# A change to a kernel

A Trainium2 kernel in raw Bass. Each change is traced through the code before it is run; then its result is given, and at the end why.

## The inputs

From the reference program:

~~~python
D_MODEL = 1024
BATCH = 1
SEQ = 512
DEPTH = 1
N_MEM = 256
D_MIX = D_MODEL
D_HYENA = D_MIX // 2
HYENA_GROUPS = 8
HYENA_ORDER = 2
D_MLSTM = D_MIX - D_HYENA
MLSTM_HEADS = 4
MLSTM_HEAD_DIM = D_MLSTM // MLSTM_HEADS
MLSTM_CHUNK = 64
FILTER_BANDS = 16
FILTER_EMB = 1 + 2 * FILTER_BANDS
FILTER_HIDDEN = 64
FILTER_DIRS = 2
FILTER_CH = HYENA_ORDER * FILTER_DIRS * D_HYENA
FILTER_OUT_SCALE = 0.05
DECAY_TARGET = 1e-2
SHORT_DECAY_PCT = 0.3
LONG_DECAY_PCT = 1.5
XATTN_HEADS = 4
XATTN_HEAD_DIM = D_MODEL // XATTN_HEADS
D_FF = 4 * D_MODEL
EPS = 1e-6
HY_COLS = (HYENA_ORDER + 1) * D_HYENA
ML_QK_COLS = 2 * D_MLSTM
ML_GATE_COLS = 4 * MLSTM_HEADS
D_IN_PROJ = HY_COLS + ML_QK_COLS + 2 * D_MLSTM + ML_GATE_COLS
CHUNK = 64
CONV_WIDTH = D_MODEL
CONV_GROUPS = 16
CONV_K = 3
LRU_WIDTH = D_MODEL
LRU_HEADS = 16
LRU_HEAD_DIM = LRU_WIDTH // LRU_HEADS
LRU_CONV_K = 4
LRU_C = 8.0
D_FF_2 = ((-(-8 * D_MODEL // 3)) + 255) // 256 * 256
RMS_EPS = 1e-6
def setup_inputs(seed=0):
    out = dict(first_inputs(seed))
    for name, value in second_inputs(seed + 1).items():
        if name != "x":
            out[name + "_2"] = value
    return out
def setup_inputs(seed=0):
    import zlib
    import numpy as np
    out = dict(_drawn_inputs(seed))
    spreads = {}
    factors = {'hy_filt_freq1': 8.0,
     'hy_filt_freq2': 8.0,
     'hy_norm_g': 4.124,
     'ml_conv_b': 4.245,
     'ml_norm_g': 3.862,
     'norm_x_g': 8.0,
     'norm_mem_g': 8.0,
     'norm_ff_g': 2.793,
     'lru_ba_2': 24.096,
     'lru_bx_2': 8.0,
     'gate_bias_2': 8.0,
     'ln2_g_2': 4.804}
    for name, (base, spread) in spreads.items():
        noise = np.random.default_rng([zlib.crc32(name.encode()), seed]).standard_normal(out[name].shape)
        drawn = base * np.exp(spread * noise) if base else spread * noise
        out[name] = jnp.asarray(drawn.astype(out[name].dtype))
    for name, factor in factors.items():
        out[name] = (out[name] * factor).astype(out[name].dtype)
    return out
~~~

## The kernel

This version passes the check below. Parts that the changes do not touch are left out, as marked.

~~~python
import math
from contextlib import ExitStack
import numpy as np
import concourse.bass as bass
from concourse import mybir
F32 = mybir.dt.float32
F32R = mybir.dt.float32r
ALU = mybir.AluOpType
ACT = mybir.ActivationFunctionType
AX = mybir.AxisListType
P = 128
T = 512
TT = T // P
HALF = T // 2
D = 1024
KT = D // P
MEM = 256
EPS = 1e-6
RING = 4
# ... lines 20 to 29 left out
S_WOUT = S_HY + 2 * N_HY
# ... lines 31 to 70 left out
KB = 1024
# ... lines 72 to 76 left out
class Chain:
    def __init__(self, eng, sem):
        self.eng, self.sem, self.n, self.off = eng, sem, 0, 0
    def add(self, ins):
        ins.then_inc(self.sem, 1)
        self.n += 1
    def sync(self):
        self.eng.wait_ge(self.sem, self.off + self.n)
# ... lines 85 to 102 left out
def build(nc, A, out):
    ctx = ExitStack()
    with ctx:
        def at(name, cols, offset, dt=F32):
            return nc.alloc_sbuf_tensor_at("m_" + name, [P, cols], dt, offset=SBUF0 + offset)
        def sem(name):
            return ctx.enter_context(nc.semaphore(name))
# ... lines 110 to 113 left out
        XH = at("XH", KT * T, 64 * KB, F32R)
        XL = at("XL", KT * T, 80 * KB, F32R)
# ... lines 116 to 129 left out
        TM = at("TM", 16 * T, 96 * KB)
# ... lines 131 to 142 left out
        sel = at("sel", 4 * P, 192 * KB + 3584)
        ZH = at("ZH", TT * T, 136 * KB + 128, F32R)
        ZL = at("ZL", TT * T, 144 * KB + 128, F32R)
        QH = at("QH", 8 * T, 120 * KB, F32R)
        QL = at("QL", 8 * T, 32 * KB, F32R)
        skip = at("skip", 2 * T, 192 * KB + 3584)
        qs = at("qs", 4 * T, 64 * KB)
        x_res = at("x_res", KT * T, 136 * KB + 128)
        ftmp = at("ftmp", 2 * T, 188 * KB + 128)
        memf = at("memf", KT * MEM, 152 * KB)
        mem_sq = at("mem_sq", KT * MEM, 64 * KB)
        NH = at("NH", KT * MEM, 160 * KB, F32R)
        NL = at("NL", KT * MEM, 168 * KB, F32R)
        K = at("K", KT * MEM, 48 * KB)
# ... lines 157 to 163 stand in the diff
        AL = at("AL", KT * T, 112 * KB, F32R)
        BH = at("BH", KT * T, 128 * KB, F32R)
        BL = at("BL", KT * T, 144 * KB, F32R)
        uH = at("uH", T, 160 * KB, F32R)
        uL = at("uL", T, 162 * KB, F32R)
        pX = at("pX", T + 3, 164 * KB)
        pA = at("pA", T + 2, 167 * KB)
        t2 = [at(f"t2_{i}", T, (170 + 2 * i) * KB) for i in range(11)]
        e0 = at("e0", T, 192 * KB + 3584)
        e1 = at("e1", T, 192 * KB + 5632)
        small = 192 * KB
        const = at("const", NCOL + 4 * P, small + 256)
        sums = at("sums", 16, small + 256 + (NCOL + 4 * P) * 4)
        ident = const[:, NCOL:NCOL + P]
# ... lines 178 to 180 left out
        s0 = at("s0", T, small + 9760)
        s1 = at("s1", T, small + 11808)
# ... lines 183 to 188 left out
        ps = ctx.enter_context(nc.psum_tensor("ps", [P, 8, T], F32))
        def tile(buf, k):
            return buf[:, k * T:(k + 1) * T]
        def tap(kind, half, k):
            n = (kind * 2 + half) * 2 * TT + k
# ... lines 194 to 196 left out
        def f(ap):
            return ap.bitcast(F32)
# ... lines 199 to 239 left out
        g_cols = sem("g_cols")
        g_colsv = sem("g_colsv")
        m_qk = sem("m_qk")
        m_row = sem("m_row")
        m_arg = sem("m_arg")
        m_exp = sem("m_exp")
        m_w = sem("m_w")
        m_out = sem("m_out")
        m_outused = sem("m_outused")
        m_o = sem("m_o")
        m_sums = sem("m_sums")
        n_inv = sem("n_inv")
        n_root = sem("n_root")
# ... lines 253 to 258 stand in the diff
        q_hi = sem("q_hi")
        p_ready = sem("p_ready")
        p_last = sem("p_last")
        sq_in = sem("sq_in")
        sq_out = sem("sq_out")
        mix_hi = sem("mix_hi")
        i_used = sem("i_used")
        mem_ready = sem("mem_ready")
        mem_sqr = sem("mem_sqr")
        mem_col = sem("mem_col")
        s_done = sem("s_done")
        s_max = sem("s_max")
        s_exp = sem("s_exp")
        s_prob = sem("s_prob")
        s_t = sem("s_t")
        s_tcopy = sem("s_tcopy")
        s_o = sem("s_o")
# ... lines 276 to 294 left out
        def causal(n):
            d, j = n // TT % 2, n % TT
            return slice(0, (j + 1) * P) if d else slice(j * P, T)
# ... lines 298 to 326 left out
        def _(pool):
            def low(slot):
                c = slice(slot * STRIP, (slot + 1) * STRIP)
                nc.gpsimd.tensor_tensor(w_lo[:, c], raw[:, c], f(w_hi[:, c]), ALU.subtract).then_inc(lo_ready, 1)
# ... lines 331 to 341 left out
            for o in range(2):
                for j in range(TT - 1):
                    pool.wait_ge(q_hi, o * TT + j + 1)
                    b = (j % 2) * 2
                    nc.gpsimd.tensor_tensor(QL[:, 2 * j * T:(2 * j + 2) * T], qs[:, b * T:(b + 2) * T],
                                            f(QH[:, 2 * j * T:(2 * j + 2) * T]), ALU.subtract).then_inc(p_ready, 1)
# ... lines 348 to 351 left out
        def _(pe):
            def three(dst, slot, k, xh, xl, first, last):
                c = slice(slot * STRIP + k * P, slot * STRIP + (k + 1) * P)
# ... lines 355 to 357 left out
            def strip(n, slot, bank, xh, xl, kt=KT, taken=None, needs=None, counts=None, width=T):
# ... lines 359 to 363 left out
                for k in range(kt):
                    if counts is not None:
                        pe.wait_ge(counts[0], counts[1] + (k + 1))
                    mm = three(ps[:, bank, 0:width], slot, k, xh[:, k * width:(k + 1) * width],
                               xl[:, k * width:(k + 1) * width], k == 0, k == kt - 1)
                mm.then_inc(pe_done, 1)
# ... lines 370 to 380 left out
            for n in range(N_KV):
# ... lines 382 to 384 left out
                elif n % 2:
# ... lines 386 to 390 left out
                    for mt in range(2):
                        for k in range(KT):
                            a = slice(k * MEM + mt * P, k * MEM + (mt + 1) * P)
                            dst = ps[:, bank, mt * 2 * P:(mt + 1) * 2 * P]
                            pe.matmul(dst, NH[:, a], both[0][:, :, k, :], start=(k == 0), stop=False)
                            pe.matmul(dst, NH[:, a], both[1][:, :, k, :], start=False, stop=False)
                            mm = pe.matmul(dst, NL[:, a], both[0][:, :, k, :], start=False, stop=(k == KT - 1))
                    mm.then_inc(pe_done, 2)
                if n == 0:
                    pe.wait_ge(mem_sqr, 1)
                    for k in range(KT):
                        mm = pe.matmul(ps[:, 7, 0:MEM], ones, mem_sq[:, k * MEM:(k + 1) * MEM],
                                       start=(k == 0), stop=(k == KT - 1))
                    mm.then_inc(norm_all, 1)
# ... lines 405 to 407 left out
                if n == 3:
                    pe.wait_ge(norm_rstd, 1)
                    for mt in range(2):
                        mm = pe.matmul(ps[:, 6, mt:mt + 1], rstd[0:1, mt * P:(mt + 1) * P], ones[0:1, 0:1],
                                       start=True, stop=True)
                    mm.then_inc(mem_col, 1)
                if n in TAPS_AFTER:
# ... lines 415 to 421 left out
                    for g in range(4):
                        mm = pe.matmul(ps[:, 4 + g, :], hid[0:64, tt * P:(tt + 1) * P],
                                       w3[0:64, g * T:(g + 1) * T], start=True, stop=True)
                    mm.then_inc(f_tap, 1)
            pe.wait_ge(evac, E_SPEC)
            pe.wait_ge(f_pair, 2 * TT)
            for s in range(N_SPEC):
# ... lines 429 to 432 left out
                for part in range(2 if s < 4 else 1):
                    for o in range(2):
                        for k in range(TT):
                            mm = three(ps[:, (s % 2) * 4 + part * 2 + o, :], n % RING, part * TT + k,
                                       tap(part, 0, o * TT + k), tap(part, 1, o * TT + k), k == 0, k == TT - 1)
                mm.then_inc(pe_done, 1)
# ... lines 439 to 441 left out
            def transposed(bank, b):
                for tt in range(TT):
                    mm = pe.transpose(ps[:, bank, tt * P:(tt + 1) * P], cbuf[:, b * T + tt * P:b * T + (tt + 1) * P],
                                      ident)
                return mm
# ... lines 447 to 465 left out
            def blocks(first, end):
                for b in range(first, end):
# ... lines 468 to 474 left out
                    mm = three(ps[:, 2 + m % 2, :], n % RING, k, tile(XH, k), tile(XL, k), k == 0, k == KT - 1)
                    if k == KT - 1:
                        mm.then_inc(pe_done, 1)
            blocks(0, BLOCKS_FIRST)
            pe.wait_ge(g_rows, 1)
            for q, src in enumerate((gA, gE)):
                if q:
                    pe.wait_ge(g_em, 1)
                for d in range(2):
                    for tt in range(TT):
                        c = q * 32 + (d * TT + tt) * 4
                        mm = pe.transpose(ps[:, 7, c:c + 4], src[0:4, d * T + tt * P:d * T + (tt + 1) * P],
                                          ident[0:4, 0:4])
            mm.then_inc(g_cols, 1)
# ... lines 489 to 496 left out
            def outputs(unit):
# ... lines 498 to 503 left out
                for tt in range(TT):
                    js = range(tt, TT) if d else range(tt + 1)
                    for j in js:
                        v = (hd * TT + j) * (P + 1)
                        mm = pe.matmul(ps[:, 6 + tt // 2, (tt % 2) * 256:(tt % 2) * 256 + P + 1],
                                       weights(unit * TT + j, tt), VX[:, v:v + P + 1],
                                       start=(j == js[0]), stop=(j == js[-1]))
                mm.then_inc(m_out, 1)
# ... lines 512 to 526 left out
            def back(first, tiles, count0):
                for q in range(4):
# ... lines 529 to 531 left out
                    for tt in range(TT):
                        c = (first + q) * T + tt * P
                        mm = pe.transpose(ps[:, b, tt * P:(tt + 1) * P], TM[:, c:c + P], ident)
                    mm.then_inc(y_back, 1)
            for o in range(2):
                pe.wait_ge(z_ready, 2 * (o + 1))
                if o == 0:
                    pe.wait_ge(m_w, STEPS)
                    pe.wait_ge(evac, E_HY)
                for q, (kind, j) in enumerate(HY_ORDER):
                    n = S_HY + o * N_HY + (2 if kind == "I" else 0) + j // 2
                    pe.wait_ge(lo_ready, n + 1)
                    if o == 0 and q == 2:
                        pe.wait_ge(y_ready, 1)
                        back(12, 4, 0)
                    b = (j % 2) * 2
                    if kind == "F":
                        if o or j >= 2:
                            pe.wait_ge(evac, E_HY + o * TT + j - 1)
                        for part in range(2):
# ... lines 552 to 558 stand in the diff
                            pe.wait_ge(p_ready, o * (TT - 1) + j + 1)
                        else:
                            pe.wait_ge(p_last, o + 1)
                        if j == 0:
                            pe.wait_ge(mixed, 4)
                            if o:
                                pe.wait_ge(i_used, TT)
                        for part in range(2):
                            half = (part + j // 2) % 2
                            for k in range(2):
                                mm = three(ps[:, 4 + half * 2 + k, :], n % RING, b * 2 + part * 2 + k,
                                           tile(QH, 2 * j + part), tile(QL, 2 * j + part), j == 0, j == 3)
                        if j % 2:
                            mm.then_inc(pe_done, 1)
# ... lines 573 to 579 left out
            for u in range(4):
                for k in range(4):
                    if u == 0:
                        pe.wait_ge(mixed, 4 + k + 1)
                    mm = three(ps[:, u, :], (S_WOUT + u) % RING, k, tile(XH, k), tile(XL, k), False, k == 3)
                mm.then_inc(pe_done, 1)
            for u in range(4, N_SQ):
                strip(S_WOUT + u, (S_WOUT + u) % RING, u - 4, XH, XL, taken=E_WOUT + u - 3)
            square(S_WQ, E_WQ, YH, YL, (x_ready, KT), second=2)
            def scores(hd):
                if hd == 0:
                    pe.wait_ge(evac, E_WQ + 2)
                elif hd == 1:
                    pe.wait_ge(evac, E_XO)
                else:
                    pe.wait_ge(s_exp, TT * (hd - 1))
                for tt in range(TT):
                    for dt in range(2):
                        c = 2 * hd + dt
                        mm = pe.matmul(ps[:, (1 - hd % 2) * 6 + tt // 2, (tt % 2) * MEM:(tt % 2 + 1) * MEM],
# ... lines 600 to 608 stand in the diff
                for mt in range(2):
                    for tt in range(TT):
# ... lines 611 to 627 stand in the diff
                    first = isinstance(c, int) and i == 0 and u == 0
                    strip(c * 16 + i * 4 + (S_FF + u), (S_FF + u) % RING, u, YH, YL,
                          taken=c * 16 + i * 4 + (E_FF + u - 3), counts=(x_ready, 2 * KT) if first else None)
                    if first:
                        norm(3)
            def ff_down(c):
                with pe.Fori(0, 2) as i:
                    for u in range(4):
                        strip(c * 16 + i * 4 + (S_FF + 8 + u), (S_FF + u) % RING, u, FH, FL,
                              taken=c * 16 + i * 4 + (E_FF + 8 + u - 3), counts=(hidden, c * 8) if u == 0 else None)
            ff_up(0, 0)
            ff_up(0, 1)
            ff_down(0)
            with pe.Fori(1, 4) as c:
# ... lines 642 to 644 left out
            def in_turn(i):
                for v in range(2):
                    for u in range(6):
# ... lines 648 to 660 left out
                        for g in range(2):
                            mm = three(ps[:, 4 + g, :], s, g, uH[:], uL[:], True, True)
                        mm.then_inc(pe_done, 1)
# ... lines 664 to 666 left out
            with pe.Fori(0, KT) as m:
                for u, (xh, xl) in enumerate(((XH, XL), (AH, AL), (XH, XL), (BH, BL))):
# ... lines 669 to 690 left out
        def _(act):
            def high(n, slot, count):
                act.wait_ge(landed[slot], count * 16)
                c = slice(slot * STRIP, (slot + 1) * STRIP)
                act.activation(w_hi[:, c], raw[:, c], ACT.Copy).then_inc(hi_ready, 1)
# ... lines 696 to 702 left out
            def root(n, dst=rstd):
                act.wait_ge(norm_inv, n + 1)
                c = slice(0, MEM if n == 0 else T)
                act.activation(dst[:, c], s0[:, c], ACT.Sqrt).then_inc(norm_rstd, 1)
# ... lines 707 to 729 left out
            for q in range(2 * TT):
                tt, o = divmod(q, 2)
                act.wait_ge(f_sd, q + 1)
                for kind in range(2):
                    ins = act.activation(tap(kind, 0, o * TT + tt), tile(sd[q % 2], kind), ACT.Copy)
                    if kind:
                        ins.then_inc(f_hi, 1)
                    else:
                        ins.then_inc(achain, 1)
# ... lines 739 to 744 left out
            for s in range(N_SPEC):
                ahead(S_SPEC + s)
                act.wait_ge(pe_done, S_SPEC + s + 1)
                for part in range(2 if s < 4 else 1):
                    for o in range(2):
                        dst = HB[:, o * T:(o + 1) * T] if s == 4 else tile((Hc, Hs)[part], o * TT + s)
                        ins = act.activation(dst, ps[:, (s % 2) * 4 + part * 2 + o, :], ACT.Copy)
                        if o == 1 and (part == 1 or s == 4):
                            ins.then_inc(evac, 1)
                        else:
                            ins.then_inc(achain, 1)
# ... lines 756 to 758 left out
            for u in range(N_VO):
                ahead(S_VO + u)
                act.wait_ge(t_done, u + 1)
                if u < 4:
                    vx = VX[:, u * TT * (P + 1):(u + 1) * TT * (P + 1)].rearrange("p (a c) -> p a c", a=TT)[:, :, 0:P]
                    act.activation(vx, ps[:, 4 + u % 2, :].rearrange("p (a c) -> p a c", a=TT), ACT.Copy
# ... lines 765 to 783 left out
            def keep(m):
                act.wait_ge(z_turned, m + 1)
                act.activation(tile(TM, m), ps[:, 4, :], ACT.Copy).then_inc(z_kept, 1)
            def out_squares(hd):
                act.wait_ge(m_o, hd + 1)
                squared = tile(QK, hd) if hd < 3 else tile(qs, 0)
                for tt in range(TT):
                    c = slice((12 + hd) * T + tt * P, (12 + hd) * T + (tt + 1) * P)
                    act.activation(squared[:, tt * P:(tt + 1) * P], TM[:, c], ACT.Square,
                                   accum_out=sums[:, hd * TT + tt:hd * TT + tt + 1]).then_inc(m_sums, 1)
            ahead(S_Z + 1)
            keep(0)
            ahead(S_Z + 2)
            keep(1)
            act.wait_ge(g_cols, 1)
            for n in range(STEPS):
                act.wait_ge(m_arg, n + 1)
                e = (s0, s1)[n % 2][:, causal(n)]
                act.activation(e, e, ACT.Exp).then_inc(m_exp, 1)
                if n > 2 * TT and n % (2 * TT) == 4:
                    out_squares(n // (2 * TT) - 1)
                for m in range(2, N_Z):
                    if m > 2 and first_step(m * KT + 1) == n - 1:
# ... lines 807 to 818 stand in the diff
            for q in range(4):
                act.wait_ge(y_back, q + 1)
                act.activation(tile(XH, 4 + q), ps[:, 6 + q % 2, :], ACT.Copy, scale=col("ml_g", q)
                               ).then_inc(mix_hi, 1)
            def product_high(o, j):
                act.wait_ge(q_sum, o * TT + j + 1)
                b = (j % 2) * 2
                act.activation(QH[:, 2 * j * T:(2 * j + 2) * T], qs[:, b * T:(b + 2) * T], ACT.Copy
                               ).then_inc(q_hi, 1)
            for o in range(2):
                n = S_HY + o * N_HY
                if o:
                    act.wait_ge(pe_done, n)
                product_high(o, 0)
                product_high(o, 1)
                ahead(n + 1)
                product_high(o, 2)
                product_high(o, 3)
                ahead(n + 2)
                if o:
                    act.dma_start(x_res[:].rearrange("p (k t) -> p k t", k=KT), A["x"].rearrange("k p t -> p k t")
# ... lines 840 to 845 stand in the diff
                    act.activation(tile(qs, tt), TM[:, 0:4 * T].rearrange("p (j t c) -> p j t c", j=4, t=TT)[:, :, tt, :],
                                   ACT.Square).then_inc(sq_out, 1)
            act.wait_ge(n_inv, 2)
            act.activation(misc[:, 0:32], misc[:, 32:64], ACT.Sqrt).then_inc(n_root, 1)
            for q in range(4):
                act.wait_ge(y_back, 4 + q + 1)
                b = 6 + q % 2
                act.activation(XH[:, q * T:q * T + HALF], ps[:, b, 0:HALF], ACT.Copy, scale=col("hy_g", q)
                               ).then_inc(achain, 1)
                act.activation(XH[:, q * T + HALF:(q + 1) * T], ps[:, b, T - 1:HALF - 1:-1], ACT.Copy,
                               scale=col("hy_g", q)).then_inc(mix_hi, 1)
            for u in range(1, N_SQ):
                ahead(S_WOUT + u)
            root(2)
            squares(S_WQ, N_SQ // 4)
            def exps(hd):
                b = hd % 2
                act.wait_ge(s_max, hd + 1)
                if hd >= 2:
                    act.wait_ge(s_t, hd - 1)
                for tt in range(TT):
                    c = b * TT * MEM + tt * MEM
                    act.activation(PR[:, c:c + MEM], ps[:, (1 - b) * 6 + tt // 2, (tt % 2) * MEM:(tt % 2 + 1) * MEM],
                                   ACT.Exp, bias=misc[:, b * 16 + 4 + tt:b * 16 + 5 + tt], scale=1.0 / 16,
                                   accum_out=misc[:, b * 16 + 8 + tt:b * 16 + 9 + tt]).then_inc(s_exp, 1)
            exps(0)
# ... lines 872 to 878 stand in the diff
            root(3)
            act.wait_ge(sp_in, 1)
            act.activation(misc[:, 8:16], misc[:, 0:8], ACT.Exp, scale=-1.0).then_inc(sp_exp, 1)
            squares(S_FF, N_FF // 4)
            def lru_turn(i):
                for v in range(2):
                    for u in range(6):
                        if isinstance(i, int):
                            ahead(S_IN + i * 12 + v * 6 + u)
                            if v == 0 and u == 1:
                                root(4)
                        else:
                            ahead_in(i, 12, S_IN + v * 6 + u)
                        if u == 2:
# ... lines 893 to 899 left out
                        if u == 4:
                            act.wait_ge(lru_q, i * 2 + (v + 1))
                            act.activation(t2[10][:], s0[:], ACT.Sqrt).then_inc(lru_r, 1)
# ... lines 903 to 909 left out
            with act.Fori(0, KT) as m:
                for u in range(4):
                    ahead_in(m, 4, S_MG + u)
                    if u % 2 == 0:
                        act.wait_ge(mg_in, m * 2 + (u // 2 + 1))
                        act.activation((s0, s1)[u // 2][:], (s0, s1)[u // 2][:], ACT.Sigmoid).then_inc(mg_sig, 1)
# ... lines 916 to 918 left out
            for n, size in enumerate(FFN_CHUNKS):
# ... lines 920 to 935 left out
        def _(dve):
            ch = Chain(dve, dchain)
            def split(dh, dl, src, scale, done, n_done=1):
                ch.add(dve.tensor_scalar(dh, src, scale, None, ALU.mult))
                ch.sync()
                dve.scalar_tensor_tensor(dl, src, scale, f(dh), ALU.mult, ALU.subtract).then_inc(done, 1)
            def norm_start(n):
                dve.wait_ge(norm_all, n + 1)
                ch.add(dve.tensor_scalar(s1[:], ps[:, 7, :], 1.0 / D, EPS, ALU.mult, ALU.add))
                ch.sync()
                dve.reciprocal(s0[:], s1[:]).then_inc(norm_inv, 1)
# ... lines 947 to 949 left out
            def add_squares(src, to=acc):
                ch.add(dve.tensor_tensor(s1[:], src, src, ALU.mult))
                ch.sync()
                ch.add(dve.tensor_tensor(to[:], to[:], s1[:], ALU.add))
# ... lines 954 to 958 left out
            def argument(n):
                dve.wait_ge(f_hid, n + 1)
                a, r = s0[0:64, :], s1[0:64, :]
# ... lines 962 to 967 left out
                ch.add(dve.tensor_scalar(r, r, MAGIC, None, ALU.subtract))
# ... lines 969 to 975 left out
            def sums_and_differences(tt):
                dve.wait_ge(f_tap, tt + 1)
                for o in range(2):
# ... lines 979 to 982 left out
                    ch.add(dve.tensor_tensor(s0[:], ps[:, b, :], dec, ALU.mult))
                    bw = dve.scalar_tensor_tensor(s1[:], ps[:, b + 1, :], col("not0", tt), dec, ALU.mult, ALU.mult)
# ... lines 985 to 992 left out
                    ch.add(dve.tensor_tensor(tile(sd[q % 2], 0), s0[:], s1[:], ALU.add))
                    dve.tensor_tensor(tile(sd[q % 2], 1), s0[:], s1[:], ALU.subtract).then_inc(f_sd, 1)
# ... lines 995 to 997 left out
            def low_taps(q):
# ... lines 999 to 1001 left out
                ch.add(dve.tensor_tensor(tap(0, 1, k), tile(sd[q % 2], 0), f(tap(0, 0, k)), ALU.subtract))
                dve.tensor_tensor(tap(1, 1, k), tile(sd[q % 2], 1), f(tap(1, 0, k)), ALU.subtract).then_inc(f_pair, 1)
# ... lines 1004 to 1006 left out
            for k in range(KT):
                c = slice(k * MEM, (k + 1) * MEM)
# ... lines 1009 to 1013 left out
            ch.add(dve.tensor_scalar(s1[:, 0:MEM], ps[:, 7, 0:MEM], 1.0 / D, EPS, ALU.mult, ALU.add))
            ch.sync()
            dve.reciprocal(s0[:, 0:MEM], s1[:, 0:MEM]).then_inc(norm_inv, 1)
            dve.wait_ge(norm_rstd, 1)
            for n in range(N_KV):
# ... lines 1019 to 1022 left out
                else:
                    p, mt = divmod(n - 8, 2)
                    dve.tensor_scalar(V[:, mt * D + p * 2 * P:mt * D + (p + 1) * 2 * P],
                                      ps[:, p, mt * 2 * P:(mt + 1) * 2 * P], misc[:, mt:mt + 1], None, ALU.mult
# ... lines 1027 to 1057 left out
            with ch.loop(N_QK // 4, 8) as i:
                for u in range(4):
# ... lines 1060 to 1063 left out
                    ch.add(dve.tensor_scalar(s0[:], pbuf[:, 1:T + 1], dcol("qc1", m), dcol("qcb", m),
                                             ALU.mult, ALU.add))
                    ch.sync()
                    ch.add(dve.scalar_tensor_tensor(s1[:], pbuf[:, 0:T], dcol("qc0", m), s0[:], ALU.mult, ALU.add))
                    ch.sync()
                    dve.wait_ge(qk_free, i * 4 + (u + 1))
                    dve.scalar_tensor_tensor(cbuf[:, (u % 2) * T:(u % 2 + 1) * T], pbuf[:, 2:T + 2],
                                             dcol("qc2", m), s1[:], ALU.mult, ALU.add).then_inc(conv, 1)
# ... lines 1072 to 1090 left out
            g = slice(0, 4)
            dve.wait_ge(pe_done, S_GATE + 1)
            for d in range(2):
                q = slice(32 * d, 32 * d + 4)
                ch.add(dve.tensor_tensor(gF[g, d * T:(d + 1) * T], ps[q, 0, :], rstd[q, :], ALU.mult))
                q = slice(64 + 32 * d, 68 + 32 * d)
                ins = dve.tensor_tensor(gA[g, d * T:(d + 1) * T], ps[q, 0, :], rstd[q, :], ALU.mult)
                if d:
                    ins.then_inc(evac, 1)
                else:
                    ch.add(ins)
# ... lines 1102 to 1112 left out
            ch.add(dve.scalar_tensor_tensor(gY[g, :], gF[g, :], 0.0, gX[g, :], ALU.min, ALU.subtract))
# ... lines 1114 to 1121 left out
            ch.add(dve.tensor_tensor(gA[g, :], gA[g, :], gF[g, :], ALU.subtract))
# ... lines 1123 to 1133 left out
            def arg(n):
# ... lines 1135 to 1137 left out
                dve.tensor_scalar((s0, s1)[n % 2][:, causal(n)], ps[:, 5, causal(n)], misc[:, c:c + 1], 0.0,
                                  ALU.add, ALU.min).then_inc(m_arg, 1)
            def weigh(n):
                unit, d, j = n // TT, n // TT % 2, n % TT
                e = (s0, s1)[n % 2]
                dve.wait_ge(m_exp, n + 1)
                c = slice(j * P, (j + 1) * P)
# ... lines 1145 to 1151 left out
            def outputs(unit):
# ... lines 1153 to 1166 left out
                for tt in range(TT):
                    c = slice(tt * P, (tt + 1) * P)
                    r = misc[:, 72 + tt:73 + tt]
                    if d == 0:
                        ins = dve.tensor_scalar(acc[:, c], num[:, tt, 0:P], r, None, ALU.mult)
                    else:
                        ins = dve.scalar_tensor_tensor(acc[:, c], num[:, tt, 0:P], r, acc[:, c], ALU.mult, ALU.add)
                    if tt < TT - 1:
                        ch.add(ins)
                ins.then_inc(m_outused, 1)
# ... lines 1177 to 1183 left out
                dve.wait_ge(m_o, hd + 1)
            arg(0)
            for n in range(STEPS):
                if n + 1 < STEPS:
                    if n:
                        dve.wait_ge(m_w, n)
                    arg(n + 1)
                weigh(n)
                if n % TT == 1 and n > TT:
                    outputs(n // TT - 1)
                for m in range(3, N_Z):
                    if min(first_step((m + 1) * KT) + 1, STEPS - 1) == n:
                        z_convolved(m)
            def tview(first, tt):
# ... lines 1198 to 1219 stand in the diff
            ch.add(dve.tensor_scalar(misc[:, 16:32], sums[:], 1.0 / P, EPS, ALU.mult, ALU.add))
            ch.sync()
            dve.reciprocal(misc[:, 16:32], misc[:, 16:32]).then_inc(n_inv, 1)
            dve.wait_ge(n_root, 1)
            for hd in range(4):
                o = tile(TM, 12 + hd).rearrange("p (a c) -> p a c", a=TT)
                r = misc[:, hd * TT:(hd + 1) * TT].rearrange("p (a c) -> p a c", c=1).to_broadcast([P, TT, P])
                ins = dve.tensor_tensor(o, o, r, ALU.mult)
                if hd < 3:
                    ch.add(ins)
            ins.then_inc(y_ready, 1)
            for q in range(4):
                dve.wait_ge(y_back, q + 1)
                dve.wait_ge(mix_hi, q + 1)
                dve.scalar_tensor_tensor(tile(XL, 4 + q), ps[:, 6 + q % 2, :], col("ml_g", q), f(tile(XH, 4 + q)),
                                         ALU.mult, ALU.subtract).then_inc(mixed, 1)
            def skip_product(o):
                for tt in range(TT):
                    ch.add(dve.tensor_tensor(tview(0, tt), tview(0, tt), v3(skip[:, o * T:(o + 1) * T]), ALU.mult))
# ... lines 1239 to 1241 left out
            for o in range(2):
                if o:
                    skip_product(o)
                for j in range(TT):
# ... lines 1246 to 1251 left out
                    ch.add(dve.tensor_tensor(s0[:], zc, hc, ALU.mult))
                    ch.add(dve.tensor_tensor(s1[:], zs, hs, ALU.mult))
                    ch.add(dve.tensor_tensor(ta, zc, hs, ALU.mult))
                    dve.tensor_tensor(tb, zs, tile(HB, o) if j == 0 else hc, ALU.mult).then_inc(evac, 1)
                    ch.sync()
                    dve.wait_ge(evac, E_HY + o * TT + j + 1)
                    if j >= 2:
                        dve.wait_ge(p_ready, o * (TT - 1) + j - 1)
                    elif o and j == 0:
                        dve.wait_ge(p_ready, TT - 1)
                    b = (j % 2) * 2
                    ch.add(dve.tensor_tensor(tile(qs, b), s0[:], s1[:], ALU.subtract))
                    ch.sync()
                    dve.tensor_tensor(tile(qs, b + 1), ta, tb, ALU.add).then_inc(q_sum, 1)
                    dve.wait_ge(q_sum, o * TT + j + 1)
                dve.wait_ge(q_hi, (o + 1) * TT)
# ... lines 1268 to 1273 stand in the diff
                dve.wait_ge(pe_done, S_HY + (o + 1) * N_HY)
                for k in range(2):
                    for tt, x in ((k, s0), (2 + k, s1)):
                        ch.add(dve.tensor_tensor(v3(x[:]), v3(ps[:, 4 + k, :]), tview(0, tt), ALU.add))
                    ch.sync()
                    for x, op in ((s0, ALU.add), (s1, ALU.subtract)):
                        dve.tensor_tensor(x[:], x[:], ps[:, 6 + k, :], op).then_inc(i_used, 1)
                    dve.wait_ge(i_used, o * TT + 2 * k + 2)
                    for tt, x in ((k, s0), (2 + k, s1)):
                        ins = dve.tensor_tensor(tview(0, tt), v3(x[:]), tview(4 + 4 * o, tt), ALU.mult)
                        if o:
                            ins.then_inc(sq_in, 1)
                        else:
                            ch.add(ins)
                    ch.sync()
                    if o:
                        dve.wait_ge(sq_in, 2 * k + 2)
                if o:
                    for n, tt in enumerate((0, 2, 1, 3)):
# ... lines 1293 to 1300 stand in the diff
            dve.reciprocal(misc[:, 32:64], misc[:, 0:32]).then_inc(n_inv, 1)
            dve.wait_ge(n_root, 2)
            for tt in range(TT):
                r = misc[:, tt * 8:(tt + 1) * 8].rearrange("p (j g c) -> p j g c", j=4, c=1).to_broadcast([P, 4, 2, 64])
                zg = tview(0, tt).rearrange("p j (g c) -> p j g c", g=2)
                ins = dve.tensor_tensor(zg, zg, r, ALU.mult)
                if tt < TT - 1:
                    ch.add(ins)
            ins.then_inc(y_ready, 1)
            for q in range(4):
                dve.wait_ge(y_back, 4 + q + 1)
                b = 6 + q % 2
                dve.wait_ge(mix_hi, 4 + q + 1)
                for at0, src in ((0, ps[:, b, 0:HALF]), (HALF, ps[:, b, T - 1:HALF - 1:-1])):
                    c = slice(q * T + at0, q * T + at0 + HALF)
                    ins = dve.scalar_tensor_tensor(XL[:, c], src, col("hy_g", q), f(XH[:, c]), ALU.mult, ALU.subtract)
                    if at0:
                        ins.then_inc(mixed, 1)
                    else:
                        ch.add(ins)
# ... lines 1321 to 1343 left out
                                      ).then_inc(evac, 1)
            def maxima(hd):
                dve.wait_ge(s_done, TT * (hd + 1))
                m = hd % 2 * 16
                ch.sync()
                for b in range(2):
                    ch.add(dve.tensor_reduce(misc[:, m + 2 * b:m + 2 * b + 2],
                                             ps[:, (1 - hd % 2) * 6 + b, :].rearrange("p (a c) -> p a c", a=2),
                                             AX.X, ALU.max))
                ch.sync()
                dve.tensor_scalar(misc[:, m + 4:m + 8], misc[:, m:m + 4], -1.0 / 16, None, ALU.mult
                                  ).then_inc(s_max, 1)
            def outputs_pair(hd):
                for dt in range(2):
# ... lines 1358 to 1366 stand in the diff
                ch.sync()
                for tt in range(TT):
                    c = hd % 2 * TT * MEM + tt * MEM
                    x = PR[:, c:c + MEM]
                    ins = dve.tensor_scalar(x, x, misc[:, m + 12 + tt:m + 13 + tt], None, ALU.mult)
# ... lines 1372 to 1381 stand in the diff
            lam = const[:, COL["lam"]:COL["lam"] + 8]
            m = [misc[:, 8 * i:8 * i + 8] for i in range(8)]
            dve.scalar_tensor_tensor(m[0], lam, -1.0, lam, ALU.mult, ALU.max).then_inc(sp_in, 1)
            dve.wait_ge(sp_exp, 1)
            ch.add(dve.tensor_scalar(m[2], m[1], 2.0, None, ALU.add))
            ch.sync()
            ch.add(dve.reciprocal(m[3], m[2]))
            ch.sync()
            ch.add(dve.tensor_tensor(m[2], m[1], m[3], ALU.mult))
            ch.sync()
            ch.add(dve.tensor_tensor(m[3], m[2], m[2], ALU.mult))
            ch.add(dve.memset(m[4], 1.0 / 17))
            ch.sync()
            for odd in range(15, 0, -2):
# ... lines 1396 to 1412 left out
            def hidden_chunk(c):
                with ch.loop(2, 8) as i:
                    for u in range(4):
                        dve.wait_ge(pe_done, c * 16 + i * 4 + (S_FF + u + 1))
                        dve.scalar_tensor_tensor(s0[:], ps[:, u, :], 0.0, rstd[:], ALU.max, ALU.mult
                                                 ).then_inc(evac, 1)
                        dve.wait_ge(evac, c * 16 + i * 4 + (E_FF + u + 1))
                        ch.add(dve.tensor_tensor(s1[:], s0[:], s0[:], ALU.mult))
                        ch.sync()
                        split(FH[:, bass.ds(i * (4 * T) + u * T, T)], FL[:, bass.ds(i * (4 * T) + u * T, T)], s1[:],
# ... lines 1423 to 1434 left out
            with ch.loop(2, 6 * 4) as i:
                for u in range(4):
# ... lines 1437 to 1443 left out
                    ch.add(dve.tensor_scalar(s0[:], hm, dcol("fin_g", i * 4 + u), None, ALU.mult))
# ... lines 1445 to 1447 left out
                    add_squares(s0[:], e0)
# ... lines 1449 to 1451 left out
            ch.add(dve.tensor_scalar(s1[:], ps[:, 7, :], EPS / D, EPS * EPS, ALU.mult, ALU.add))
            ch.sync()
            dve.wait_ge(norm_two, 1)
            ch.add(dve.scalar_tensor_tensor(acc[:], ps[:, 6, :], 1.0 / D, s1[:], ALU.mult, ALU.add))
            ch.sync()
            dve.reciprocal(s0[:], acc[:]).then_inc(norm_inv, 1)
# ... lines 1458 to 1461 left out
            with ch.loop(4, 2 * 18) as i:
                for v in range(2):
                    mt = i * 2 + v
# ... lines 1465 to 1470 left out
                    def conv_step(dst, src, name, prev):
                        ch.sync()
                        ch.add(dve.scalar_tensor_tensor(dst[:], src, dcol(name, mt), prev[:], ALU.mult, ALU.add))
                    dve.tensor_tensor(pX[:, 3:T + 3], result(0), rstd[:], ALU.mult).then_inc(evac, 1)
                    taken(0)
                    ch.add(dve.tensor_scalar(t2[0][:], pX[:, 3:T + 3], dcol("cb3", mt), dcol("cbb", mt),
# ... lines 1477 to 1484 left out
                    ch.add(dve.tensor_scalar(t2[6][:], ps[:, 4, :], dcol("ba", mt), None, ALU.add))
                    dve.tensor_scalar(t2[7][:], ps[:, 5, :], dcol("bx", mt), None, ALU.add).then_inc(evac, 1)
# ... lines 1487 to 1490 left out
                    ch.add(dve.tensor_scalar(t2[0][:], pA[:, 2:T + 2], dcol("ca2", mt), None, ALU.mult))
                    conv_step(t2[3], pA[:, 1:T + 1], "ca1", t2[0])
                    dve.wait_ge(lru_s, i * 2 + (v + 1))
                    dve.tensor_scalar(t2[6][:], t2[6][:], misc[:, bass.ds(mt + 56, 1)], None, ALU.mult
# ... lines 1495 to 1504 left out
                    dve.tensor_tensor(AL[:, to], t2[2][:], f(AH[:, to]), ALU.subtract).then_inc(a_ready, 1)
                    dve.wait_ge(lru_e, i * 2 + (v + 1))
                    ch.add(dve.tensor_tensor(s0[:], t2[8][:], t2[8][:], ALU.mult))
                    ch.sync()
                    dve.scalar_tensor_tensor(s0[:], s0[:], 1.0, t2[9][:], ALU.add, ALU.mult).then_inc(lru_q, 1)
# ... lines 1510 to 1513 left out
                    ch.add(dve.tensor_tensor_scan(s0[:], t2[8][:], t2[7][:], 0.0, ALU.mult, ALU.add))
                    ch.sync()
                    dve.wait_ge(gelu_out, i * 2 + (v + 1))
                    ch.add(dve.tensor_tensor(t2[7][:], s0[:], t2[5][:], ALU.mult))
# ... lines 1518 to 1526 left out
            with ch.loop(KT, 3) as mt:
                for u in range(4):
                    buf = (s0, s1)[u // 2]
                    dve.wait_ge(pe_done, mt * 4 + (S_MG + u + 1))
                    if u % 2 == 0:
                        dve.tensor_tensor(buf[:], ps[:, u, :], rstd[:], ALU.mult).then_inc(evac, 1)
                        dve.wait_ge(evac, mt * 4 + (E_MG + u + 1))
                        dve.tensor_scalar(buf[:], buf[:], dcol(("gba", "gbb")[u // 2], mt), None, ALU.add
                                          ).then_inc(mg_in, 1)
                    else:
                        dve.wait_ge(mg_sig, mt * 2 + (u // 2 + 1))
                        dve.tensor_tensor((e0, e1)[u // 2][:], ps[:, u, :], buf[:], ALU.mult).then_inc(evac, 1)
                dve.wait_ge(evac, mt * 4 + (E_MG + 4))
                ch.add(dve.tensor_tensor(acc[:], e0[:], e1[:], ALU.add))
                ch.sync()
                to = bass.ds(mt * T, T)
                ch.add(dve.tensor_scalar(YH[:, to], acc[:], 1.0, None, ALU.mult))
                ch.sync()
                ch.add(dve.tensor_tensor(YL[:, to], acc[:], f(YH[:, to]), ALU.subtract))
# ... lines 1546 to 1550 left out
            for size in FFN_CHUNKS:
                with ch.loop(size // 2, 4) as i:
                    for u in range(4):
# ... lines 1554 to 1557 left out
                        dve.tensor_tensor(s0[:], ps[:, u, :], rstd[:], ALU.mult).then_inc(evac, 1)
                        dve.wait_ge(evac, i * 4 + (e + u + 1))
                        dve.wait_ge(act_out, i * 2 + (done + u // 2 + 1))
                        ch.add(dve.tensor_tensor(s1[:], s0[:], t2[u // 2][:], ALU.mult))
                        ch.sync()
                        to = bass.ds(i * (2 * T) + (u // 2) * T, T)
                        split(FH[:, to], FL[:, to], s1[:], 1.0, hidden)
# ... lines 1565 to 1617 left out
def kernel(**inputs):
# ... lines 1619 to 1631 left out
    for at, g in ((0, 1), (32, 3), (64, 0), (96, 2)):
# ... lines 1633 to 1639 left out
    for m in range(KT):
        lru = np.zeros((P, STRIP), np.float32)
        for g, w in enumerate((x["lru_wa_2"], x["lru_wx_2"])):
# ... lines 1643 to 1650 left out
    at = 0
# ... lines 1652 to 1674 left out
    for k, g in enumerate((1, 3, 0, 2)):
# ... lines 1676 to 1708 left out
~~~

## The check

Each version is built for the chip and then run in the instruction-level simulator with its race detector on. The run must end, and the outputs must be finite and agree with the reference within bounds. A version can fail by a data race, a semaphore race, a deadlock, NaN or inf, wrong values, a read of memory that it has not written, or a refusal by the build. The simulator fills memory that was never written with NaN and refuses most reads of bytes that still belong to an earlier tile.

## Change 1, to the kernel above

~~~diff
--- before.py
+++ after.py
@@ -157,7 +157,7 @@
         V = at("V", 2 * D, 56 * KB)
         Q = at("Q", KT * T, 136 * KB)
         PR = at("PR", 2 * TT * MEM, 112 * KB)
-        PT = at("PT", 2 * T, 120 * KB)
+        PT = at("PT", 4 * T, 120 * KB)
         FH = at("FH", 8 * T, 112 * KB, F32R)
         FL = at("FL", 8 * T, 128 * KB, F32R)
         AH = at("AH", KT * T, 48 * KB, F32R)
@@ -253,6 +253,8 @@
         y_ready = sem("y_ready")
         y_back = sem("y_back")
         mixed = sem("mixed")
+        z_sum = sem("z_sum")
+        z_high = sem("z_high")
         z_ready = sem("z_ready")
         freq = sem("freq")
         q_sum = sem("q_sum")
@@ -552,7 +554,7 @@
                             half = (part + j // 2) % 2
                             for k in range(2):
                                 mm = three(ps[:, b + part, :], n % RING, b * 2 + part * 2 + k,
-                                           tile(ZH, half * 2 + k), tile(ZL, half * 2 + k), k == 0, k == 1)
+                                           tile(ZH, k * 2 + half), tile(ZL, k * 2 + half), k == 0, k == 1)
                         mm.then_inc(pe_done if j % 2 else freq, 1)
                     else:
                         if j < TT - 1:
@@ -600,9 +602,7 @@
                                        Q[:, c * T + tt * P:c * T + (tt + 1) * P], K[:, c * MEM:(c + 1) * MEM],
                                        start=(dt == 0), stop=(dt == 1))
                     mm.then_inc(s_done, 1)
-            scores(0)
-            scores(1)
-            for hd in range(4):
+            def turned(hd):
                 pe.wait_ge(s_prob, hd + 1)
                 if hd >= 1:
                     pe.wait_ge(s_tcopy, hd)
@@ -611,17 +611,28 @@
                         c = (hd % 2) * TT * MEM + tt * MEM + mt * P
                         mm = pe.transpose(ps[:, 2 + mt, tt * P:(tt + 1) * P], PR[:, c:c + P], ident)
                 mm.then_inc(s_t, 1)
-                if hd < 2:
-                    scores(hd + 2)
+            def attended(hd):
                 pe.wait_ge(s_tcopy, hd + 1)
                 if hd >= 1:
                     pe.wait_ge(o_pair, 2 * hd)
                 for dt in range(2):
                     for mt in range(2):
                         c = mt * D + (2 * hd + dt) * P
-                        mm = pe.matmul(ps[:, 4 + dt, :], V[:, c:c + P], PT[:, mt * T:(mt + 1) * T],
+                        mm = pe.matmul(ps[:, 4 + dt, :], V[:, c:c + P], tile(PT, hd % 2 * 2 + mt),
                                        start=(mt == 0), stop=(mt == 1))
                     mm.then_inc(s_o, 1)
+            scores(0)
+            scores(1)
+            turned(0)
+            scores(2)
+            turned(1)
+            attended(0)
+            scores(3)
+            turned(2)
+            attended(1)
+            turned(3)
+            attended(2)
+            attended(3)
             square(S_XO, E_XO, XH, XL, (o_pair, 0))
             def ff_up(c, i):
                 for u in range(4):
@@ -807,12 +818,19 @@
                         ahead(S_Z + m)
                     if m < N_Z - 2 and first_step(m * KT + 16) == n - 1:
                         keep(m)
+            def z_highs(o):
+                for k in range(2):
+                    act.wait_ge(z_sum, 2 * o + k + 1)
+                    c = slice(2 * k * T, (2 * k + 2) * T)
+                    act.activation(ZH[:, c], qs[:, c], ACT.Copy).then_inc(z_high, 1)
             keep(N_Z - 2)
+            z_highs(0)
             keep(N_Z - 1)
             act.wait_ge(z_conv, N_Z)
             act.wait_ge(m_row, 8)
             act.dma_start(skip[:], A["skip"]).then_inc(ld_skip, 16)
             ahead(S_HY)
+            act.wait_ge(z_ready, 2)
             out_squares(3)
             act.wait_ge(n_inv, 1)
             act.activation(misc[:, 0:16], misc[:, 16:32], ACT.Sqrt).then_inc(n_root, 1)
@@ -840,6 +858,8 @@
                                   ).then_inc(ld_h, 16)
                 ahead(n + 3)
                 ahead(n + 4)
+                if o == 0:
+                    z_highs(1)
             for k in range(2):
                 for tt in (k, 2 + k):
                     act.wait_ge(sq_in, 2 * k + tt // 2 + 1)
@@ -872,7 +892,10 @@
             exps(1)
             for hd in range(4):
                 act.wait_ge(s_t, hd + 1)
-                act.activation(PT[:], ps[:, 2:4, :].rearrange("p a b -> p (a b)"), ACT.Copy).then_inc(s_tcopy, 1)
+                if hd >= 2:
+                    act.wait_ge(s_o, 2 * (hd - 1))
+                c = slice(hd % 2 * 2 * T, (hd % 2 * 2 + 2) * T)
+                act.activation(PT[:, c], ps[:, 2:4, :].rearrange("p a b -> p (a b)"), ACT.Copy).then_inc(s_tcopy, 1)
                 if hd < 2:
                     exps(hd + 2)
             squares(S_XO, N_SQ // 4)
@@ -1198,22 +1221,24 @@
                 return TM[:, first * T:(first + 4) * T].rearrange("p (j t c) -> p j t c", j=4, t=TT)[:, :, tt, :]
             def v3(ap):
                 return ap.rearrange("p (j c) -> p j c", c=P)
-            def z_pairs():
-                for k in range(2):
-                    for half, (x, op) in enumerate(((s0, ALU.add), (s1, ALU.subtract))):
-                        ch.add(dve.tensor_tensor(v3(x[:]), tview(0, k), tview(0, 2 + k), op))
-                    ch.sync()
-                    for half, x in enumerate((s0, s1)):
-                        ch.add(dve.tensor_copy(tile(ZH, half * 2 + k), x[:]))
-                    ch.sync()
-                    ch.add(dve.tensor_tensor(tile(ZL, k), s0[:], f(tile(ZH, k)), ALU.subtract))
-                    dve.tensor_tensor(tile(ZL, 2 + k), s1[:], f(tile(ZH, 2 + k)), ALU.subtract).then_inc(z_ready, 1)
-                    z_pairs.n += 1
-                    dve.wait_ge(z_ready, z_pairs.n)
-            z_pairs.n = 0
+            def z_sums(k):
+                for half, op in enumerate((ALU.add, ALU.subtract)):
+                    ins = dve.tensor_tensor(v3(tile(qs, 2 * k + half)), tview(0, k), tview(0, 2 + k), op)
+                    if half:
+                        ins.then_inc(z_sum, 1)
+                    else:
+                        ch.add(ins)
+            def z_lows(o, k):
+                dve.wait_ge(z_high, 2 * o + k + 1)
+                c = slice(2 * k * T, (2 * k + 2) * T)
+                dve.tensor_tensor(ZL[:, c], qs[:, c], f(ZH[:, c]), ALU.subtract).then_inc(z_ready, 1)
             dve.wait_ge(z_kept, 4)
             dve.wait_ge(m_w, STEPS)
-            z_pairs()
+            z_sums(0)
+            z_sums(1)
+            z_lows(0, 0)
+            z_lows(0, 1)
+            dve.wait_ge(z_ready, 2)
             outputs(7)
             ch.sync()
             dve.wait_ge(m_sums, 4 * TT)
@@ -1268,6 +1293,7 @@
                 c = slice(2 * (TT - 1) * T, 2 * TT * T)
                 dve.tensor_tensor(QL[:, c], qs[:, 2 * T:4 * T], f(QH[:, c]), ALU.subtract).then_inc(p_last, 1)
                 dve.wait_ge(p_last, o + 1)
+                dve.wait_ge(p_ready, (o + 1) * (TT - 1))
                 if o == 0:
                     skip_product(o)
                     ch.sync()
@@ -1293,8 +1319,12 @@
                         dve.wait_ge(sq_out, n + 1)
                         ch.add(dve.tensor_reduce(misc[:, tt * 8:(tt + 1) * 8],
                                                  tile(qs, tt).rearrange("p (a c) -> p a c", a=8), AX.X, ALU.add))
+                    if o == 0:
+                        z_sums(k)
                 if o == 0:
-                    z_pairs()
+                    z_lows(1, 0)
+                    z_lows(1, 1)
+                    dve.wait_ge(z_ready, 4)
             ch.sync()
             ch.add(dve.tensor_scalar(misc[:, 0:32], misc[:, 0:32], 1.0 / 64, EPS, ALU.mult, ALU.add))
             ch.sync()
@@ -1358,9 +1388,7 @@
                     k = 2 * hd + dt
                     dve.wait_ge(s_o, k + 1)
                     split(tile(XH, k), tile(XL, k), ps[:, 4 + dt, :], 1.0, o_pair)
-            maxima(0)
-            maxima(1)
-            for hd in range(4):
+            def normalised(hd):
                 m = hd % 2 * 16
                 dve.wait_ge(s_exp, TT * (hd + 1))
                 ch.add(dve.reciprocal(misc[:, m + 12:m + 16], misc[:, m + 8:m + 12]))
@@ -1372,10 +1400,17 @@
                     if tt < TT - 1:
                         ch.add(ins)
                 ins.then_inc(s_prob, 1)
-                if hd < 2:
-                    maxima(hd + 2)
-                if hd:
-                    outputs_pair(hd - 1)
+            maxima(0)
+            maxima(1)
+            normalised(0)
+            normalised(1)
+            maxima(2)
+            outputs_pair(0)
+            maxima(3)
+            normalised(2)
+            outputs_pair(1)
+            normalised(3)
+            outputs_pair(2)
             outputs_pair(3)
             residual(S_XO, E_XO, "ff_g", YH, YL)
             norm(3)
~~~

### Trace

1. Hunks in order.
 - PT grows from 2*T to 4*T columns, 120 KB to 128 KB.
 - New semaphores z_sum and z_high.
 - PE "F" products index ZH/ZL as `k * 2 + half` instead of `half * 2 + k`.
 - PE attention loop becomes `turned`/`attended`/`scores` calls; PT half is `hd % 2 * 2 + mt`.
 - ACT gains `z_highs(o)`, which copies qs to ZH: called with 0 between the last two `keep` calls and with 1 in the o == 0 pass. `act.wait_ge(z_ready, 2)` is added before `out_squares(3)`.
 - ACT's PT copy alternates halves, with an s_o wait from hd 2.
 - DVE `z_pairs` is replaced by `z_sums(k)` (writes qs) and `z_lows(o, k)` (writes ZL).
 - DVE gains `p_ready >= (o + 1) * (TT - 1)` after the last QL piece.
 - DVE end of the o loop: `z_sums(k)`, then `z_lows(1, 0)`, `z_lows(1, 1)` and a z_ready wait.
 - DVE attention order is rewritten with `normalised`.

2. PT bytes: 4*512*4 = 8192, so 120 to 128 KB. PR is 2*4*256*4 = 8192 at 112 to 120 KB. FL starts at 128 KB. PT now also covers TM tiles 14 and 15 and part of QH, both from the mixer, which precedes scores on PE. No overlap with PR or FL.

3. Layout. `z_sums(k)` writes the sum to qs tile 2k and the difference to 2k+1. `z_highs` copies tiles 2k and 2k+1 to the same ZH columns, and `z_lows` uses the same columns for ZL. So the tile index is k*2+half, exactly PE's new index. Shapes agree: 2*T on each side. The operands are SBUF for both engines.

4. First use, o = 0. Does `z_highs(0)` before `keep(N_Z - 1)` block anything? It waits z_sum 1 and 2. DVE gives these after z_kept 4 and m_w STEPS; neither printed wait needs the last keep. In DVE's step loop, the condition `min(first_step((m + 1) * KT) + 1, STEPS - 1) == n` places every `z_convolved(m)` from 3 up before `z_sums(0)`. Bank 4 is emptied by `keep(N_Z - 2)` ahead of the new wait. Bodies of `z_convolved` and `outputs` are left out, but the printed lines show no cycle.

5. Does ACT read qs tile 2k before it is complete? Only the second of the two DVE operations increments z_sum. VectorE is a strict FIFO in the Trainium skill's page "TensorE: Matmul & The Clock Gate", and the pipeline flush after each DVE operation holds the next start. The skill warns that this flush does not make a same-engine read safe. The reader here is another engine, released after the later operation finishes. `low_taps` has the same form with f_pair. On this basis the read is ordered.

6. qs occupies 64 to 72 KB, the bytes of XH tiles 0 to 3. `z_sums(0)` and `z_sums(1)` overwrite them, so PE's z blocks must be finished. They feed `z_convolved`, all of which precede it; the pe_done wait itself lies in left-out lines. Then `out_squares(3)` writes qs tile 0: the added `act.wait_ge(z_ready, 2)` puts it after both lows have read qs. DVE's `m_sums` wait precedes the next DVE write of qs.

7. The product phase at o = 0. Pool reads qs for j = 0, 1, 2 and increments p_ready to 3. The added wait is (0+1)*3 = 3, so pool has finished with qs. `q_hi >= 4` covers ACT's reads. qs is free for the second round of sums.

8. Second round, the producer of z_sum 3 and 4. The surrounding lines with their columns:
 - column 12: `for o in range(2):`
 - column 16: `for k in range(2):`
 - column 20, in the k loop: `ch.sync()`, `if o:` with `dve.wait_ge(sq_in, 2 * k + 2)` at 24
 - column 16: `if o:`, which closes the k loop
 - column 20: `for n, tt in enumerate((0, 2, 1, 3)):`, with `dve.wait_ge(sq_out, n + 1)` and the reduce at 24
 - column 20, added: `if o == 0:` with `z_sums(k)` at 24
 - column 16: `if o == 0:` with `z_lows(1, 0)` at 20

 Question: is the added `if o == 0:` a member of the k loop? At column 20 it follows the `for n, tt` statement, and its enclosing block is the column-16 `if o:`. Could another hunk have moved that `if o:`? The offset after the preceding hunk is 26, and this hunk starts 1293 to 1319, also 26, so nothing changed between them.

9. By hand. o = 0: the k loop runs 0 and 1 and updates tview(0, ·); column-16 `if o:` is false, so its whole body, the added `z_sums(k)` included, is skipped. Next, `if o == 0:` is true and `z_lows(1, 0)` runs. o = 1: the column-16 `if o:` is true, but the inner `o == 0` is false. `z_sums(k)` is therefore dead code on both trips. z_sum ends at 2, from the two calls before `outputs(7)`.

10. Consequence. `z_lows(1, 0)` does `dve.wait_ge(z_high, 3)`. z_high is incremented only in `z_highs`; ACT's `z_highs(1)` first does `act.wait_ge(z_sum, 3)`. z_sum stays at 2 and z_high at 2. DVE waits on ACT, and ACT waits on a DVE increment that was never emitted. PE then sticks at `pe.wait_ge(z_ready, 4)` with z_ready at 2. No schedule frees them.

11. Does ACT reach `z_highs(1)` earlier in the stream? It follows `ahead(n + 4)`; whatever its arrival, the wait cannot be met.

12. Attention, briefly. `attended(hd)` reads PT half hd%2; ACT's rewrite at hd = 2 waits s_o 2, i.e. `attended(0)` done. PE transposes 3 wait s_tcopy 3, so banks 2 and 3 are empty. DVE issues `normalised(0)` before `maxima(2)`, so misc columns 8 to 15 are read by `normalised(0)` before head 2 rewrites them. No fault stands out, and this code lies after the hang.

13. Weighing. The first o = 0 round appears ordered, with some left-out waits. The missing z_sum increments are certain from indentation alone and come before any output exists. The forecast is a hang in the Hyena loop at the end of o = 0, with DVE on z_high 3, ACT on z_sum 3 and PE on z_ready 4.

Verdict before the run: it deadlocks (chance of passing: 3 in 100).

### Result

The version deadlocked.

~~~text
DeadlockException: Deadlock detected!
simulate(): machine quiescent with 20 timeline(s) still parked — deadlock:
  core 0 I-2173: parked on SemWait { wait: SyncWait { sync_type: semaphore, id: 162, ant_name: Some("z_ready"), wait_mode: sem_ge_imm, wait_value: Some(4), wait_reg: None }, receive_overhead_ns: 12 }
  core 0 I-260: parked on SemWait { wait: SyncWait { sync_type: semaphore, id: 165, ant_name: Some("q_hi"), wait_mode: sem_ge_imm, wait_value: Some(5), wait_reg: None }, receive_overhead_ns: 35 }
  core 0 I-5948: parked on SemWait { wait: SyncWait { sync_type: semaphore, id: 160, ant_name: Some("z_sum"), wait_mode: sem_ge_imm, wait_value: Some(3), wait_reg: None }, receive_overhead_ns: 8 }
  core 0 I-7618: parked on SemWait { wait: SyncWait { sync_type: semaphore, id: 161, ant_name: Some("z_high"), wait_mode: sem_ge_imm, wait_value: Some(3), wait_reg: None }, receive_overhead_ns: 7 }
[cut]
~~~

## Trying a fix

Steps 8 to 10 found this fault. In the printed part of the message, I-5948 waits for `z_sum` 3, I-7618 for `z_high` 3 and I-2173 for `z_ready` 4; I-260, at `q_hi` 5, is downstream. The repair calls `z_sums(k)` inside the k loop.

~~~diff
--- before.py
+++ after.py
@@ -1315,4 +1315,6 @@
                     if o:
                         dve.wait_ge(sq_in, 2 * k + 2)
+                    else:
+                        z_sums(k)
                 if o:
                     for n, tt in enumerate((0, 2, 1, 3)):
@@ -1320,6 +1322,4 @@
                         ch.add(dve.tensor_reduce(misc[:, tt * 8:(tt + 1) * 8],
                                                  tile(qs, tt).rearrange("p (a c) -> p a c", a=8), AX.X, ALU.add))
-                    if o == 0:
-                        z_sums(k)
                 if o == 0:
                     z_lows(1, 0)
~~~

At o = 0 each k now emits one `z_sum`, so the count reaches 4 and `z_high` and `z_ready` follow. The `ch.sync()` before it covers both tview tiles, and the `q_hi`, `p_last` and `p_ready` waits free qs. The `pe_done` wait frees ZH and ZL. The rewritten attention, which the hang hid, has not run; its printed waits trace through without a cycle. Left-out lines and the race detector are the remaining risk. Chance of passing: 85 in 100.

The patched version passed the check.

The pass confirms that emitting `z_sums(k)` at o = 0 clears the hang, and that the rewritten attention, now reached, ends with right values and no race reported; the patched version was not run on a chip. This cures the fault and gives up no part of the change. Both sums could also be issued under the later `if o == 0:`, before `z_lows(1, 0)`; that form was not run.

## Why change 1 failed

The deciding rule, from the code: a wait whose increments are never emitted cannot be met. Before the change the second round's `z_pairs()` made sums, copies and lows in one call under one `if o == 0:`, so no part could be skipped alone. A chip would hang too; the Trainium skill's page "Debugging Trainium Hangs" lists unsatisfiable semaphore waits as a cause.

The trace in hindsight. The forecast of a deadlock was right, and steps 8 to 10 decided it.

Step 5 is false in "the pipeline flush after each DVE operation holds the next start": the Trainium skill's page "VectorE: DVE Perf Modes" adds that a next operation that is not held starts earlier. The ordering of the two sums was thus not shown that way for a chip; the same `z_sums` lines passed in the simulator.

Step 4 rested on the unprinted `N_Z` and `first_step`, step 6 on an unseen wait. ACT's park in the second round shows that the first round completed. Step 2 leaves out `FH` and `AL`, both 112 to 128 KB, which also share PT's bytes; their printed writes come only after attention. Step 12 was untested by the failing run; the patched version runs that code and passes.

To carry over. When a loop body is split into producer and consumer calls across engines, read the nesting of every guard around a moved producer and count its increments, summed over the trips, against each wait on that semaphore.
